# A change to a kernel

A Trainium2 kernel in raw Bass. Each change is traced through the code before it is run; then its result is given, and at the end why.

## The inputs

From the reference program:

~~~python
D_MODEL = 1024
BATCH = 1
SEQ = 512
DEPTH = 2
HEAD_DIM = 64
N_DIFF_HEADS = 8
DIFF_QK_DIM = 32
N_NA_HEADS = 8
DIFF_QK_W = N_DIFF_HEADS * 2 * DIFF_QK_DIM
DIFF_V_W = N_DIFF_HEADS * HEAD_DIM
NA_W = N_NA_HEADS * HEAD_DIM
MIX_WIDTH = DIFF_V_W + NA_W
IN_PROJ_W = 2 * DIFF_QK_W + DIFF_V_W + 3 * NA_W
GRID_W = 64
NA_WIN_H = 8
NA_WIN_W = 16
T5_BUCKETS = 32
T5_MAX_EXACT = 8
T5_MAX_DIST = 128
Q_BLOCK = 128
PEER_HEADS = 8
PEER_N_KEYS = 128
PEER_N_EXPERTS = PEER_N_KEYS * PEER_N_KEYS
PEER_KEY_DIM = 256
PEER_TOPK = 16
PEER_CHUNK = 128
LN_EPS = 1e-5
NEG_INF = -1e30
kernel_name = "hymba_diff_natten_peer_deepnorm_encoder"
_drawn_inputs = setup_inputs
def setup_inputs(seed: int = 0) -> dict:
    key = jax.random.key(seed)
    ks = jax.random.split(key, 20)
    beta = (8 * DEPTH) ** -0.25
    nrm = jax.random.normal
    x = nrm(ks[0], (BATCH, SEQ, D_MODEL), jnp.float32)
    col_scale = jnp.concatenate([jnp.ones((2 * DIFF_QK_W,), jnp.float32),
                                 jnp.full((DIFF_V_W,), beta, jnp.float32),
                                 jnp.ones((2 * NA_W,), jnp.float32),
                                 jnp.full((NA_W,), beta, jnp.float32)])
    w_in = nrm(ks[1], (DEPTH, D_MODEL, IN_PROJ_W), jnp.float32) * (D_MODEL ** -0.5) * col_scale
    w_out = nrm(ks[2], (DEPTH, MIX_WIDTH, D_MODEL), jnp.float32) * (MIX_WIDTH ** -0.5) * beta
    lam_q1 = nrm(ks[3], (DEPTH, DIFF_QK_DIM), jnp.float32) * 0.1
    lam_k1 = nrm(ks[4], (DEPTH, DIFF_QK_DIM), jnp.float32) * 0.1
    lam_q2 = nrm(ks[5], (DEPTH, DIFF_QK_DIM), jnp.float32) * 0.1
    lam_k2 = nrm(ks[6], (DEPTH, DIFF_QK_DIM), jnp.float32) * 0.1
    diff_norm_g = 1.0 + 0.02 * nrm(ks[7], (DEPTH, HEAD_DIM), jnp.float32)
    t5_bias = 0.1 * nrm(ks[8], (T5_BUCKETS, N_DIFF_HEADS), jnp.float32)
    na_rpb = 0.1 * nrm(ks[9], (DEPTH, N_NA_HEADS, 2 * NA_WIN_H - 1, 2 * NA_WIN_W - 1), jnp.float32)
    ln1_g = 1.0 + 0.02 * nrm(ks[10], (DEPTH, D_MODEL), jnp.float32)
    ln1_b = 0.02 * nrm(ks[11], (DEPTH, D_MODEL), jnp.float32)
    peer_wq = nrm(ks[12], (DEPTH, D_MODEL, PEER_HEADS * PEER_KEY_DIM), jnp.float32) * (D_MODEL ** -0.5)
    peer_keys = nrm(ks[13], (DEPTH, 2, PEER_N_KEYS, PEER_KEY_DIM // 2), jnp.float32) * ((PEER_KEY_DIM // 2) ** -0.5)
    peer_u = nrm(ks[14], (DEPTH, PEER_N_EXPERTS, D_MODEL), jnp.float32) * (D_MODEL ** -0.5)
    peer_v = nrm(ks[15], (DEPTH, PEER_N_EXPERTS, D_MODEL), jnp.float32) * beta
    ln2_g = 1.0 + 0.02 * nrm(ks[16], (DEPTH, D_MODEL), jnp.float32)
    ln2_b = 0.02 * nrm(ks[17], (DEPTH, D_MODEL), jnp.float32)
    return {"x": x, "w_in": w_in, "w_out": w_out, "lam_q1": lam_q1, "lam_k1": lam_k1,
            "lam_q2": lam_q2, "lam_k2": lam_k2, "diff_norm_g": diff_norm_g, "t5_bias": t5_bias,
            "na_rpb": na_rpb, "ln1_g": ln1_g, "ln1_b": ln1_b, "peer_wq": peer_wq,
            "peer_keys": peer_keys, "peer_u": peer_u, "peer_v": peer_v,
            "ln2_g": ln2_g, "ln2_b": ln2_b}
def setup_inputs(seed=0):
    import zlib
    import numpy as np
    out = dict(_drawn_inputs(seed))
    spreads = {}
    factors = {'na_rpb': 3.254}
    for name, (base, spread) in spreads.items():
        noise = np.random.default_rng([zlib.crc32(name.encode()), seed]).standard_normal(out[name].shape)
        drawn = base * np.exp(spread * noise) if base else spread * noise
        out[name] = __import__('jax').numpy.asarray(drawn.astype(out[name].dtype))
    for name, factor in factors.items():
        out[name] = (out[name] * factor).astype(out[name].dtype)
    return out
~~~

## The kernel

This version passes the check below. Parts that the changes do not touch are left out, as marked.

~~~python
import math
from contextlib import ExitStack
import concourse.bass as bass
from concourse import mybir
F32 = mybir.dt.float32
F32R = mybir.dt.float32r
U32 = mybir.dt.uint32
ALU = mybir.AluOpType
ACT = mybir.ActivationFunctionType
AX_X = mybir.AxisListType.X
P = 128
D = 1024
T = 512
DEPTH = 2
DC = D // P
TT = T // P
HD = 64
QK = 32
NDH = 8
NNH = 8
NH = NDH + NNH
GW = 64
GR = T // GW
WIN_H, WIN_W = 8, 16
BUCKETS, MAX_EXACT, MAX_DIST = 32, 8, 128
# ... lines 26 to 28 left out
PH = 8
NK = 128
TOPK = 16
NE = NK * NK
HK = PH * TOPK
EPS = 1e-5
ALPHA = (2 * DEPTH) ** 0.25
# ... lines 36 to 40 left out
DRS = 2 * WIN_H - 1
RPW = 2 * GW
NBR = 2 * GR - 2
UNITS = TT * NH
MAPS = 2 * NDH
PARTS = 2 * DIFF_TILES
EG = 2
NG = NK // EG
GT = 4
GU = 8
NR = 16
TD = T - P
TG = TT - 1
# ... lines 54 to 65 left out
    half = BUCKETS // 2
# ... lines 67 to 101 left out
        self.landed = [sem(f"g_landed{i}") for i in range(RING)]
# ... lines 103 to 116 left out
def add_row(nc, dve, tail, xt, base, j):
    dve.wait_ge(tail.landed[j % RING], base * (16 // RING) + (16 * (j // RING + 1) + 16 * HK // RING))
    dve.wait_ge(tail.used, base + (HK + j))
    nc.vector.scalar_tensor_tensor(xt, tail.ring[j % RING][:, :], tail.h[:, bass.ds(base + j, 1)], xt,
                                   ALU.mult, ALU.add).then_inc(tail.used, 1)
# ... lines 122 to 135 left out
class Chain:
    def __init__(self, sem, eng):
        self.sem, self.eng, self.n = sem, eng, 0
    def done(self, ins):
        self.n += 1
        ins.then_inc(self.sem, 1)
    def wait(self):
        self.eng.wait_ge(self.sem, self.n)
# ... lines 144 to 149 left out
def transpose_x(nc, x, ident, bank, xt_done):
    for n in range(2 * TT):
        tt = n // 2
        for j in range(4):
            c = 4 * (n % 2) + j
            ins = nc.tensor.transpose(bank[n][:, j * P:(j + 1) * P], x[:, tt, c * P:(c + 1) * P], ident[:, :])
        ins.then_inc(xt_done, 1)
# ... lines 157 to 161 left out
def x_low(nc, dve, bank, xh, xl, xh_done, xl_done, parts):
    for n in parts:
        _, cs, ts = x_part(n)
        dve.wait_ge(xh_done, n + 1)
        nc.vector.tensor_tensor(xl[:, cs, ts], bank[n][:, :].rearrange("p (c t) -> p c t", c=4),
                                xh[:, cs, ts].bitcast(F32), ALU.subtract).then_inc(xl_done, 1)
def norm_stats(nc, chain, xt, st, mv, pow_in, pow_asked):
    for i in range(2):
        chain.done(nc.vector.bn_stats(st[:, i, :], xt[:, i * 512:(i + 1) * 512]))
    chain.wait()
    chain.done(nc.vector.bn_aggr(mv[:, :], st[:, :, :]))
    chain.wait()
    nc.vector.tensor_scalar(pow_in, mv[:, 1:2], EPS, None, ALU.add).then_inc(pow_asked, 1)
def norm_apply(nc, dve, chain, xt, mv, g, b, pow_out, pow_done, nth):
    chain.done(nc.vector.scalar_tensor_tensor(xt, xt, mv[:, 0:1], g, ALU.subtract, ALU.mult))
    chain.wait()
    dve.wait_ge(pow_done, nth)
    chain.done(nc.vector.scalar_tensor_tensor(xt, xt, pow_out, b, ALU.mult, ALU.add))
def setup(nc, a, per):
    with ExitStack() as ctx:
# ... lines 182 to 198 left out
        def _(pool):
            nc.gpsimd.memset(per["ident"][:, :], 0.0).then_inc(zeroed, 1)
# ... lines 201 to 223 left out
def mixed_order(lead):
    diff, near = list(range(NDH)), list(range(NDH, NH))
    order, diff = diff[:lead], diff[lead:]
    while diff:
        order += [near.pop(0), diff.pop(0)]
    return order + near
def parts(scratch, s, kind, m, count, t, width):
    return at(scratch, ((s * PARTS + kind * DIFF_TILES) * P + m * QK) * T + t, [[T, QK], [QK * T, count], [1, width]])
def project(nc, l, a, per, diff, qkv, tb, lam, sem, t5_scratch, rpb_scratch, parts_scratch):
    x, ident = per["x"], per["ident"]
# ... lines 234 to 237 left out
    BANKS = 8
    IN_W = IN_BLOCKS * BW
    HB = BW // 2
    HALVES = 2 * IN_BLOCKS
    with ExitStack() as ctx:
# ... lines 243 to 258 left out
        def _(sp):
            def load(j):
                src = at(a["w_in"], l * (D * IN_W) + j * HB, [[IN_W, P], [P * IN_W, DC], [1, HB]])
                if j >= 2:
                    sp.wait_ge(lo_done, j - 1)
                sp.dma_start(raw[j % 2][:, :, :], src).then_inc(loaded[j % 2], 16)
            load(0)
            load(1)
            for i, n in enumerate(("lam_q1", "lam_k1", "lam_q2", "lam_k2")):
# ... lines 268 to 277 stand in the diff
                sp.wait_ge(part_lo, n + 1)
                sp.dma_start(at(parts_scratch, n * P * T, [[T, P], [PARTS * P * T, 2], [1, T]]),
                             stage[:, n % 2, :, :].bitcast(F32)).then_inc(part_out[n % 2], 16)
            store(0)
            store(1)
            for j in range(4, HALVES):
                load(j)
# ... lines 285 to 301 left out
        def _(act):
# ... lines 303 to 307 left out
            def move_out(j):
                for r in range(2):
# ... lines 310 to 317 left out
                    if j // 2 in (2, 5):
                        dst = qkv[j // 2][:, 2 * r:2 * r + 2, j % 2 * HB:(j % 2 + 1) * HB]
                        src = bank[n % BANKS][:, :].rearrange("p (t f) -> p t f", t=2)
                    else:
                        dst, src = qkv[j // 2][:, j % 2 * 2 + r, :], bank[n % BANKS][:, :]
                    nc.scalar.activation(dst, src, ACT.Copy, scale=scale[j // 2]).then_inc(out_done, 1)
# ... lines 324 to 334 left out
        def _(dve):
            def split(j):
                dve.wait_ge(hi_done, j + 1)
                nc.vector.tensor_tensor(wl[j % 2][:, :, :], raw[j % 2][:, :, :],
                                        wh[j % 2][:, :, :].bitcast(F32), ALU.subtract).then_inc(lo_done, 1)
# ... lines 340 to 345 left out
            for i in range(2):
                ins = nc.vector.tensor_tensor_reduce(lqk[:, 2 * i, :], lqk[:, 2 * i, :], lqk[:, 2 * i + 1, :], 1.0,
                                                     0.0, ALU.mult, ALU.add, ls[:, i:i + 1])
            ins.then_inc(lam_a, 1)
# ... lines 350 to 356 left out
            for j in range(HALVES):
# ... lines 358 to 361 left out
                if j == 2:
                    dve.wait_ge(lam_b, 1)
                    chain.done(nc.vector.tensor_tensor(ls[:, 4:5], ls[:, 3:4], ls[:, 2:3], ALU.subtract))
                    chain.wait()
                    nc.vector.tensor_tensor(ls[:, 5:6], ls[:, 4:5], lcon[:, 0:1], ALU.subtract)
        @block.tensor
        def _(pe):
            transpose_x(nc, x, ident, bank, xt_done)
            pe.wait_ge(xl_done, 2 * TT)
            for j in range(HALVES):
                pe.wait_ge(lo_done, j + 1)
                h_, l_ = wh[j % 2], wl[j % 2]
                for r in range(2):
# ... lines 375 to 380 left out
                    if j // 2 in (2, 5):
                        for t in range(2):
                            ts = slice((2 * r + t) * P, (2 * r + t + 1) * P)
                            for c in range(DC):
                                ins = three_pass(nc, out[:, t * HB:(t + 1) * HB], xh[:, c, ts], xl[:, c, ts],
                                                 h_[:, c, :], l_[:, c, :], c == 0, c == DC - 1)
                    else:
                        fs = slice(r * P, (r + 1) * P)
                        for c in range(DC):
                            ins = three_pass(nc, out[:, :], h_[:, c, fs], l_[:, c, fs], xh[:, c, :], xl[:, c, :],
                                             c == 0, c == DC - 1)
                    ins.then_inc(tile_done, 1)
def attend(nc, l, a, per, diff, qkv, tb, lam, sem, rpb_scratch, parts_scratch):
    x, ident = per["x"], per["ident"]
# ... lines 395 to 398 left out
    with ExitStack() as ctx:
        m = Mem(nc, ctx)
        nb = m.sb("na_toeplitz", [P, NNH, NBR, GW])
        wo = m.sb("w_out_half", [P, DC, D // 2])
        wo_end = tb[:, 0:DC, 0:D // 2]
        lnp = m.sb("ln1_params", [P, 2, D])
        qn = m.sb("q_na_rows", [P, 4, 2, P])
        PB = 3
# ... lines 407 to 409 left out
        z = [m.sb(f"rowsum{i}", [P, 2, NH]) for i in range(2)]
        rz = m.sb("rowsum_inv", [P, NH])
        cf = m.sb("map1_factor", [P, 2])
        cat = m.sb("heads_out", [P, NH, HD])
        ms = m.sb("heads_ms", [P, 2, NDH])
        catT = m.sb("heads_outT", [P, DC, P])
        sq = catT[:, 0:DC // 2, :].rearrange("p c (h d) -> p (c h) d", d=HD)
        st = m.sb("bn_st", [P, 2, 6])
        mv = m.sb("bn_mv", [P, 2])
        rs = m.sb("ln_rs", [P, 2])
        SB = 4
        S = [m.bank(f"S{i}") for i in range(SB)]
        Tb, Hb = m.bank("Tb"), m.bank("Hb")
        O = [m.bank(f"O{i}") for i in range(2)]
        wo_in, ln_in, placed = sem("a_wo"), sem("a_ln_in"), sem("a_placed")
        qd_in = [sem(f"a_qd_in{g}") for g in range(NDH // 2)]
        nb_in, nb_ready = [sem(f"a_nb{h}") for h in range(NNH)], sem("a_nb_ready")
        scored, maxed, expd, mixed = sem("a_scored"), sem("a_maxed"), sem("a_expd"), sem("a_mixed")
        turned, moved, summed = sem("a_turned"), sem("a_moved"), sem("a_summed")
        pow_asked, pow_done = sem("a_pow_asked"), sem("a_pow_done")
        cat_done, cat_turned, cat_moved, hid, x_done = (
            sem("a_cat"), sem("a_cat_turned"), sem("a_cat_moved"), sem("a_hid"), sem("a_x"))
# ... lines 432 to 443 stand in the diff
            return head(u) < NDH
# ... lines 445 to 458 stand in the diff
        def _(sp):
            def load_q(qt, g):
                for b in range(4):
                    sp.dma_start(qd[b * QK:(b + 1) * QK, 4 * g:4 * g + 4, :].bitcast(F32),
                                 parts(parts_scratch, b // 2, 0, 4 * g, 4, qt * P, P)).then_inc(qd_in[g], 16)
            def load_wo(dst, i):
                sp.dma_start(dst, at(a["w_out"], l * (D * D) + i * (D // 2), [[D, P], [P * D, DC], [1, D // 2]]))\
                    .then_inc(wo_in, 16)
            def unit(u):
                if u < UNITS and is_diff(u):
                    n, before = maps(u)
                    if head(u) % 2 == 1 and u + NH < UNITS:
                        sp.wait_ge(scored, before + n)
                        load_q(u // NH + 1, head(u) // 2)
                    if u == (TT - 1) * NH + LAST_DIFF[TT - 1]:
                        sp.wait_ge(maxed, before + n)
                        load_wo(wo_end, half(TT - 1, 1))
            def tail(qt, piece):
                if piece == "mul_1" and qt + 1 < TT:
                    sp.wait_ge(hid, 2 * qt + 1)
                    load_wo(wo[:, :, :], half(qt, 1))
            for g in range(NDH // 2):
                load_q(0, g)
            for h in range(NNH):
                for r in range(2):
                    src = at(rpb_scratch, (h * DRS + 1 - r) * GW * RPW + GW - 1,
                             [[RPW - 1, GW], [GW * RPW, NBR], [1, GW]])
                    sp.dma_start(nb[r * GW:(r + 1) * GW, h, :, :], src).then_inc(nb_in[h], 16)
# ... lines 487 to 493 stand in the diff
                nc.gpsimd.tensor_tensor(qn[:, g, :, :], nqT[:, g, None, qt * P:(qt + 1) * P].to_broadcast([P, 2, P]),
                                        per["halves"][:, :, None].to_broadcast([P, 2, P]), ALU.mult)\
                    .then_inc(placed, 1)
            def unit(u):
                if u + NH < UNITS and not is_diff(u) and head(u) % 2 == 1:
                    n, before = maps(u)
                    pool.wait_ge(scored, before + n)
                    place(u // NH + 1, (head(u) - NDH) // 2)
            def tail(qt, piece):
                if piece == "read_diff":
                    pool.wait_ge(pow_asked, 2 * qt + 1)
                    nc.gpsimd.tensor_tensor(ms[:, 1, :], ms[:, 0, :], per["mhalf"][:, 0:NDH],
                                            ALU.pow).then_inc(pow_done, 1)
                if piece == "stats":
                    pool.wait_ge(pow_asked, 2 * qt + 2)
                    nc.gpsimd.tensor_tensor(rs[:, 1:2], rs[:, 0:1], per["mhalf"][:, 0:1],
                                            ALU.pow).then_inc(pow_done, 1)
            for g in range(NNH // 2):
                place(0, g)
            for h in range(NNH):
                pool.wait_ge(nb_in[h], 32)
# ... lines 515 to 521 stand in the diff
                n, before = maps(u)
                for k in range(n):
                    act.wait_ge(maxed, before + k + 1)
                    ins = nc.scalar.activation(s[u % PB][:, k, :], s[u % PB][:, k, :], ACT.Exp, scale=-1.0,
                                               bias=mx[u % PB][:, k:k + 1],
                                               accum_out=z[u // NH % 2][:, k, head(u):head(u) + 1])
                ins.then_inc(expd, 1)
            def move(u):
                act.wait_ge(turned, u + 1)
                if u >= 2:
                    act.wait_ge(summed, u - 1)
                nc.scalar.copy(wT[u % 2][:, :, :].rearrange("p a b -> p (a b)"), Tb[:, :]).then_inc(moved, 1)
# ... lines 534 to 541 stand in the diff
                    act.wait_ge(cat_turned, 2 * qt + (2 - i))
# ... lines 543 to 550 stand in the diff
            def maxima(u):
                qt, h = u // NH, head(u)
                n, before = maps(u)
                if u >= PB:
                    dve.wait_ge(turned, u - PB + 1)
                for k in range(n):
# ... lines 557 to 559 left out
                    if is_diff(u):
                        bias = tb[:, h, (TT - 1 - qt) * P:(TT - 1 - qt) * P + T]
                    else:
                        bias = nb[:, h - NDH, GR - 2 - 2 * qt:2 * GR - 2 - 2 * qt, :].rearrange("p r c -> p (r c)")
                    nc.vector.tensor_tensor_reduce(s[u % PB][:, k, :], S[(before + k) % SB][:, :], bias, -1.0,
                                                   -GONE, ALU.add, ALU.min,
                                                   mx[u % PB][:, k:k + 1]).then_inc(maxed, 1)
            def mix(u):
# ... lines 568 to 570 left out
                zz, h = z[u // NH % 2], head(u)
                chain.done(nc.vector.reciprocal(cf[:, 0:1], zz[:, 1, h:h + 1]))
                chain.wait()
                chain.done(nc.vector.scalar_tensor_tensor(cf[:, 1:2], cf[:, 0:1], neglam, zz[:, 0, h:h + 1],
                                                          ALU.mult, ALU.mult))
                chain.wait()
                nc.vector.scalar_tensor_tensor(s[u % PB][:, 0, :], s[u % PB][:, 1, :], cf[:, 1:2],
                                               s[u % PB][:, 0, :], ALU.mult, ALU.add).then_inc(mixed, 1)
# ... lines 579 to 585 stand in the diff
                xt = x[:, qt, :]
                if piece in ("read_diff", "read_na"):
                    i = 0 if piece == "read_diff" else 1
                    units = NH * qt + (NH if i == 1 else LAST_DIFF[qt] + 1)
                    hs = slice(NDH * i, NDH * (i + 1))
                    dve.wait_ge(expd, units)
                    chain.done(nc.vector.reciprocal(rz[:, hs], z[qt % 2][:, 0, hs]))
                    chain.wait()
                    dve.wait_ge(summed, units)
                    ins = nc.vector.tensor_tensor(cat[:, hs, :], O[i][:, :].rearrange("p (h d) -> p h d", h=NDH),
                                                  rz[:, hs, None].to_broadcast([P, NDH, HD]), ALU.mult)
                    ins.then_inc(o_read[i], 1)
                if piece == "read_diff":
                    dve.wait_ge(o_read[0], qt + 1)
                    chain.done(nc.vector.tensor_tensor(sq, d, d, ALU.mult))
                    chain.wait()
                    chain.done(nc.vector.tensor_reduce(ms[:, 0, :], sq, AX_X, ALU.add))
                    chain.wait()
                    nc.vector.tensor_scalar(ms[:, 0, :], ms[:, 0, :], 1.0 / HD, EPS, ALU.mult,
                                            ALU.add).then_inc(pow_asked, 1)
                if piece == "gain":
                    dve.wait_ge(pow_done, 2 * qt + 1)
                    chain.done(nc.vector.tensor_tensor(d, d, ms[:, 1, :, None].to_broadcast([P, NDH, HD]), ALU.mult))
                    chain.wait()
                    nc.vector.tensor_tensor(d, d, gd[:, None, :].to_broadcast([P, NDH, HD]),
                                            ALU.mult).then_inc(cat_done, 1)
                if piece in ("add_0", "add_1"):
                    i = int(piece == "add_1")
# ... lines 614 to 627 stand in the diff
                qt, h = u // NH, head(u)
                n, before = maps(u)
                if h % 2 == 0:
                    if is_diff(u):
                        pe.wait_ge(qd_in[h // 2], 64 * (qt + 1))
                    else:
                        pe.wait_ge(placed, qt * (NNH // 2) + (h - NDH) // 2 + 1)
                for k in range(n):
                    if before + k >= SB:
                        pe.wait_ge(maxed, before + k - SB + 1)
                    out = S[(before + k) % SB]
                    if is_diff(u):
                        q, key = qd[:, 2 * h + k, :], kd[:, 2 * h + k, :]
                    else:
                        q, key = qn[:, (h - NDH) // 2, h % 2, :], nkT[:, (h - NDH) // 2, :]
                    ins = nc.tensor.matmul(out[:, :], q, key, start=True, stop=True)
                    ins.then_inc(scored, 1)
            def turn(u):
                if is_diff(u):
                    pe.wait_ge(mixed, NDH * (u // NH) + head(u) + 1)
# ... lines 648 to 651 left out
                for k in range(TT):
                    ins = nc.tensor.transpose(Tb[:, k * P:(k + 1) * P], s[u % PB][:, 0, k * P:(k + 1) * P],
                                              ident[:, :])
                ins.then_inc(turned, 1)
            def values(u):
                h = head(u)
                pe.wait_ge(moved, u + 1)
                if h % NDH == 0 and u >= NH:
                    pe.wait_ge(o_read[h // NDH], u // NH)
                v = dv if is_diff(u) else nv
                for k in range(TT):
                    ins = nc.tensor.matmul(O[h // 8][:, h % 8 * HD:(h % 8 + 1) * HD], wT[u % 2][:, k, :],
                                           v[:, k, h % 8 * HD:(h % 8 + 1) * HD], start=(k == 0), stop=(k == TT - 1))
# ... lines 665 to 676 stand in the diff
                if piece in ("turn_na", "turn_diff"):
# ... lines 678 to 684 stand in the diff
                            pe.wait_ge(x_done, 2 * qt)
# ... lines 686 to 706 stand in the diff
    SETS = 2 * TT
    BLOCKS = GB
    SPLITS = [("half", "best")] * 2 + [("half", "best", "keys")] * 6
    TILES = 2 * PH
    RANK_BITS = 8
    RANK = float(1 << RANK_BITS)
    with ExitStack() as ctx:
# ... lines 714 to 746 left out
        def _(sp):
            def load(n):
                if n < PH:
                    src = at(a["peer_wq"], l * (D * WQ_W) + n * 2 * P, [[WQ_W, P], [P * WQ_W, DC], [1, 2 * P]])
                else:
                    src = u_group(a, l, n - PH)
                if n >= 2:
                    sp.wait_ge(lo_done, n - 1)
                sp.dma_start(raw[n % 2][:, :, :], src).then_inc(loaded[n % 2], 16)
# ... lines 756 to 771 left out
        def _(act):
# ... lines 773 to 788 left out
            def move_s(n):
                act.wait_ge(s_done, n + 1)
                dst = sc[n // 2][:, :, :].rearrange("p (t f) k -> p t f k", f=2)[:, :, n % 2, :]
                nc.scalar.copy(dst, bank[4 + n % 4][:, :].rearrange("p (t k) -> p t k", t=TT)).then_inc(s_moved, 1)
# ... lines 793 to 805 left out
            for tt in range(TG):
                act.wait_ge(turned, tt + 1)
                for i in range(3):
                    ins = nc.scalar.copy(picks[i][:, tt * P:(tt + 1) * P], bank[4 + tt][:, i * P:(i + 1) * P])
                ins.then_inc(moved, 1)
        @block.vector
        def _(dve):
            chain = Chain(own, dve)
            def split(n):
                dve.wait_ge(hi_done, n + 1)
                nc.vector.tensor_tensor(wl[n % 2][:, :, :], raw[n % 2][:, :, :],
                                        wh[n % 2][:, :, :].bitcast(F32), ALU.subtract).then_inc(lo_done, 1)
            def top16(rows, src, rest, vals, idx):
                for r in range(rows):
                    chain.done(nc.vector.max(vals[:, r, 0:8], src[:, r, :]))
                chain.wait()
# ... lines 822 to 824 left out
                chain.wait()
                for r in range(rows):
                    chain.done(nc.vector.max(vals[:, r, 8:16], rest[:, r, :]))
                chain.wait()
                for r in range(rows):
                    chain.done(nc.vector.max_index(idx[:, r, 8:16], vals[:, r, 8:16], rest[:, r, :]))
                chain.wait()
# ... lines 832 to 943 left out
            def scores(n):
                pe.wait_ge(t_moved, n + 1)
                if n >= 4:
                    pe.wait_ge(s_moved, n - 3)
                for tt in range(TT):
                    ins = nc.tensor.matmul(bank[4 + n % 4][:, tt * P:(tt + 1) * P], qT[n % 2][:, tt * P:(tt + 1) * P],
                                           keys[:, n % 2, :], start=True, stop=True)
                ins.then_inc(s_done, 1)
# ... lines 952 to 960 left out
def gates(nc, l, a, per, xh, xl, picks, stream, tail, stored, hid_out, gate_scratch, hidden_scratch, sem):
# ... lines 962 to 965 left out
    TPS = 2
    ST = TPS * GU * GT
    CHUNKS = EG * DC // GU
    with ExitStack() as ctx:
        m = Mem(nc, ctx)
        A = [m.sb(f"onehot1_{i}", [P, GT, NK]) for i in range(2)]
# ... lines 972 to 987 left out
        def _(sp):
            def load(i, k):
                u_at = sp.snap(l * (NG * UW) + (i * (TPI * UW) + (NR + k) * UW))
                sp.wait_ge(u_ready, i * TPI + (GB + k - 1))
                sp.dma_start(u_raw[k % 2][:, :, :], at(a["uT"], u_at, [[DC * EG * P, P], [EG * P, DC], [1, EG * P]]))\
                    .then_inc(u_in[k % 2], 16)
# ... lines 994 to 1009 left out
        def _(dve):
            def split_u(i, k):
                dve.wait_ge(u_split, i * TPI + (GB + k + 1))
                nc.vector.tensor_tensor(u_lo[k % 2][:, :, :], u_raw[k % 2][:, :, :], u_hi[k % 2][:, :, :].bitcast(F32),
                                        ALU.subtract).then_inc(u_ready, 1)
# ... lines 1015 to 1037 left out
        def _(pe):
            def body(i, first):
                for k in range(TPI):
                    for u in range(GU):
# ... lines 1042 to 1044 left out
                        for t in range(GT):
                            ins = nc.tensor.matmul(bank[u % 4][:, t * NK:(t + 1) * NK], A[u % 2][:, t, :],
                                                   B[u % 2][:, t, :], start=True, stop=True)
                        ins.then_inc(g_done, 1)
# ... lines 1049 to 1054 left out
                        for c in range(u * CHUNKS % DC, u * CHUNKS % DC + CHUNKS):
                            ins = three_pass(nc, hb[e][:, 0:TD], u_hi[k % 2][:, c, es], u_lo[k % 2][:, c, es],
                                             xh[:, c, 0:TD], xl[:, c, 0:TD], c == 0, c == DC - 1)
                        if c == DC - 1:
                            ins.then_inc(hid_done, 1)
            iterations(pe, body)
        @block.scalar
        def _(act):
# ... lines 1063 to 1072 left out
            def body(i, first):
                for k in range(TPI):
# ... lines 1075 to 1077 left out
                    for u in range(GU):
                        act.wait_ge(g_done, i * (TPI * GU) + (k * GU + u + 1))
                        dst = stage[k // TPS][:, :, (k % TPS * GU + u) * GT:(k % TPS * GU + u + 1) * GT]
                        nc.scalar.copy(dst, bank[u % 4][:, :].rearrange("p (t b) -> p b t", t=GT)).then_inc(g_moved, 1)
# ... lines 1082 to 1085 left out
def experts(nc, l, a, per, xh, xl, stream, tail, stored, hid_out, gate_scratch, hidden_scratch, sem):
    x = per["x"]
    ST = TD // STAGES
    with ExitStack() as ctx:
# ... lines 1090 to 1094 left out
        v_hi, v_lo = zip(*[(m.sb(f"v_hi{s}", [P, EG, D], F32R), m.sb(f"v_lo{s}", [P, EG, D], F32R))
                           for s in range(2)])
        g_raw = [m.sb(f"g_raw{s}", [P, STAGES, EG, ST]) for s in range(2)]
        v_raw, v_in = [m.sb(f"v_raw{s}", [P, EG, D]) for s in range(2)], stream.v_in
        lnp = m.sb("ln2_params", [P, 2, D])
        st = m.sb("bn_st2", [P, 2, 6])
        mv = [m.sb(f"bn_mv2_{t}", [P, 2]) for t in range(TT)]
        rs = [m.sb(f"ln_rs2_{t}", [P, 2]) for t in range(TT)]
        OUTS = TG * 2
        ob = [m.bank(f"o_bank{i}") for i in range(OUTS)]
        hb = [m.bank(f"h_bank{e}") for e in range(EG)]
        u_flat = [t[:, :, :].rearrange("p c u -> p (c u)") for t in u_raw]
        h_raw = [t[:, 0:EG * TD].rearrange("p (e t) -> p e t", e=EG) for t in u_flat]
        g_view = [t[:, :, :, :].rearrange("p s e t -> p s (e t)") for t in g_raw]
        g_in = [sem(f"e_g_in{s}") for s in range(2)]
        u_in, u_split, u_ready = stream.loaded, stream.hi_done, stream.lo_done
        ln_in = sem("e_ln_in")
        v_split, v_ready = sem("e_vh"), sem("e_vl")
# ... lines 1113 to 1119 stand in the diff
        PAIRS = NS // 2
        LAST = NG // 2 - 1
        ORDER = [TG, *range(TG)]
        @block.sync
        def _(sp):
            def load_v_g(i, k, first, group, group_k):
                v_at = sp.snap(l * (NE * D) + (group * (2 * EG * D) + group_k * EG * D))
                g_at = sp.snap(group * (2 * EG * ST) + group_k * EG * ST)
                if not first:
                    sp.wait_ge(v_ready, i * 2 + (k - 1))
                sp.dma_start(v_raw[k][:, :, :], at(a["peer_v"], v_at, [[NK * D, P], [D, EG], [1, D]]))\
                    .then_inc(v_in[k], 16)
                if not first:
# ... lines 1133 to 1135 left out
            def load_u(i, k):
                u_at = sp.snap(l * (NG * UW) + (i * (2 * UW) + (NS + k) * UW))
# ... lines 1138 to 1140 left out
            def load_hidden(j, k, first=False):
# ... lines 1142 to 1144 left out
                else:
                    sp.wait_ge(w_ready, j * (2 * EG) + (NF * EG + EG * (k - 1)))
# ... lines 1147 to 1156 left out
            sp.dma_start(lnp[:, 0, :], at(a["ln2_g"], l * D, [[0, P], [1, D]])).then_inc(ln_in, 16)
            sp.dma_start(lnp[:, 1, :], at(a["ln2_b"], l * D, [[0, P], [1, D]])).then_inc(ln_in, 16)
# ... lines 1159 to 1170 left out
        def _(act):
# ... lines 1172 to 1181 left out
            def gelu(i, k, first=False):
                for e in range(EG):
                    act.wait_ge(hid_done, i * (2 * EG) + (EG * k + e + 1))
                    if not first:
                        act.wait_ge(w_ready, i * (2 * EG) + (EG * (k - 1) + e + 1))
                    nc.scalar.activation(hg[e][:, :], hb[e][:, 0:TD], ACT.Gelu).then_inc(act_done, 1)
            def split_w(i, k, first=False, hidden=False):
                if not first:
                    act.wait_ge(out_done, i * 2 + (k - 1))
                for e in range(EG):
                    act.wait_ge(gated, i * (2 * EG) + (EG * k + e + 1))
                    src = h_raw[k][:, e, :] if hidden else hg[e][:, :]
                    nc.scalar.copy(w_hi[k][e][:, :], src).then_inc(w_split, 1)
# ... lines 1195 to 1213 left out
            split_v(TURNS, 1)
            gelu(TURNS, 1)
            split_w(TURNS, 1)
            prepare(NF // 2, 0)
            with act.Fori(NF // 2, NG // 2 - 1) as i:
# ... lines 1219 to 1224 stand in the diff
            def split_u(i, k):
                dve.wait_ge(u_split, i * 2 + (EB + k + 1))
                nc.vector.tensor_tensor(u_lo[k][:, :, :], u_raw[k][:, :, :], u_hi[k][:, :, :].bitcast(F32),
                                        ALU.subtract).then_inc(u_ready, 1)
            def split_v(i, k):
                dve.wait_ge(v_split, i * 2 + (k + 1))
                nc.vector.tensor_tensor(v_lo[k][:, :, :], v_raw[k][:, :, :], v_hi[k][:, :, :].bitcast(F32),
                                        ALU.subtract).then_inc(v_ready, 1)
            def weigh(i, k, hidden=False):
# ... lines 1234 to 1236 left out
                src = [h_raw[k][:, e, :] if hidden else hg[e][:, :] for e in range(EG)]
                for e in range(EG):
                    if not hidden:
                        dve.wait_ge(act_done, i * (2 * EG) + (EG * k + e + 1))
                    by_stage = src[e].rearrange("p (s t) -> p s t", s=STAGES)
                    nc.vector.tensor_tensor(by_stage, by_stage, g_raw[k][:, :, e, :], ALU.mult).then_inc(gated, 1)
                for e in range(EG):
                    dve.wait_ge(w_split, i * (2 * EG) + (EG * k + e + 1))
                    nc.vector.tensor_tensor(w_lo[k][e][:, :], src[e], w_hi[k][e][:, :].bitcast(F32),
                                            ALU.subtract).then_inc(w_ready, 1)
# ... lines 1247 to 1249 left out
            xt = x[:, TG, :]
# ... lines 1251 to 1265 left out
            chain.done(nc.vector.tensor_scalar(xt, xt, ALPHA, None, ALU.mult))
            dve.wait_ge(tail_act, 1)
            chain.done(nc.vector.tensor_tensor(tail.h[:, :], tail.h[:, :], tail.gate[:, :], ALU.mult))
            chain.wait()
# ... lines 1270 to 1274 left out
            for j in range(A_PAIR):
                add_row(nc, dve, tail, xt, rows, j)
            rows += A_PAIR
            prepare(NF // 2, 0)
            with dve.Fori(NF // 2, LAST) as i:
                for k in range(2):
                    prepare(i + k, 1 - k)
                    for j in range(A_PAIR // 2):
                        add_row(nc, dve, tail, xt, i * A_PAIR + (rows - NF // 2 * A_PAIR), k * (A_PAIR // 2) + j)
# ... lines 1284 to 1311 stand in the diff
                gather(nc, pool, a, tail, n)
            for n, tt in enumerate(ORDER):
# ... lines 1314 to 1323 stand in the diff
                pe.wait_ge(u_ready, i * 2 + (EB + k + 1))
                for e in range(EG):
                    if not first:
                        pe.wait_ge(act_done, i * (2 * EG) + (EG * (k - 1) + e + 1))
                    es = slice(e * P, (e + 1) * P)
                    for c in range(DC):
                        ins = three_pass(nc, hb[e][:, 0:TD], u_hi[k][:, c, es], u_lo[k][:, c, es],
                                         xh[:, c, 0:TD], xl[:, c, 0:TD], c == 0, c == DC - 1)
                    ins.then_inc(hid_done, 1)
            def outputs(i, k, first=False, last=False):
                pe.wait_ge(v_ready, i * 2 + (k + 1))
                pe.wait_ge(w_ready, i * (2 * EG) + EG * (k + 1))
                for o in range(OUTS):
                    ts, ds = slice(o // 2 * P, (o // 2 + 1) * P), slice(o % 2 * 512, (o % 2 + 1) * 512)
                    for e in range(EG):
                        ins = three_pass(nc, ob[o][:, :], w_hi[k][e][:, ts], w_lo[k][e][:, ts],
                                         v_hi[k][:, e, ds], v_lo[k][:, e, ds],
                                         first and e == 0, last and e == EG - 1)
                    if last:
                        ins.then_inc(out_ready, 1)
                if not last:
                    ins.then_inc(out_done, 1)
# ... lines 1346 to 1362 left out
def build(nc, a, out):
    t5_scratch = nc.dram_tensor("t5_vectors", [NDH, P, REL], F32).ap()
    rpb_scratch = nc.dram_tensor("rpb_rows", [NNH * DRS, GW, RPW], F32).ap()
# ... lines 1366 to 1370 left out
        sem = Sems(nc, ctx)
        per = {
            "x": m.sb("x_sb", [P, TT, D]),
            "ident": m.sb("ident", [P, P]),
# ... lines 1375 to 1413 left out
def kernel(**inputs):
# ... lines 1415 to 1425 left out
    maps, aps = {}, {}
    for n, v in arrays.items():
        maps[f"in_{n}"] = v
        aps[n] = nc.dram_tensor(f"in_{n}", v.shape, mybir.dt.from_np(v.dtype), kind="ExternalInput").ap()
# ... lines 1430 to 1433 left out
~~~

## The check

Each version is built for the chip and then run in the instruction-level simulator with its race detector on. The run must end, and the outputs must be finite and agree with the reference within bounds. A version can fail by a data race, a semaphore race, a deadlock, NaN or inf, wrong values, a read of memory that it has not written, or a refusal by the build. The simulator fills memory that was never written with NaN and refuses most reads of bytes that still belong to an earlier tile.

## Change 1, to the kernel above

~~~diff
--- before.py
+++ after.py
@@ -268,10 +268,10 @@
                 sp.dma_start(lqk[:, i, :], at(a[n], l * QK, [[0, P], [1, QK]])).then_inc(par_in, 16)
             sp.dma_start(lcon[:, :], at(a["c_lam"], l * 2, [[0, P], [1, 2]])).then_inc(par_in, 16)
             sp.dma_start(gd[:, :], at(a["diff_norm_g"], l * HD, [[0, P], [1, HD]])).then_inc(par_in, 16)
+            load(2)
+            load(3)
             sp.dma_start(rpb_scratch, at(a["na_rpb"], l * (NNH * DRS * RPW), [[RPW, NNH * DRS], [0, GW], [1, RPW]]))\
                 .then_inc(rpb_copied, 16)
-            load(2)
-            load(3)
             sp.dma_start(at(t5_scratch, 0, [[NDH * REL, P], [REL, NDH], [1, REL]]),
                          per["t5_vec"][:, None, :].to_broadcast([P, NDH, REL])).then_inc(t5_stored, 16)
             def store(n):
@@ -432,12 +432,14 @@
         o_read = [sem(f"a_o_read{i}") for i in range(2)]
         own = sem("a_dve")
         block = ctx.enter_context(nc.Block("attend"))
-        LEAD = 4 if True else 2
-        ORDERS = [mixed_order(LEAD if qt == 0 else 2) for qt in range(TT)]
+        ORDERS = [list(range(NH))] * TT
         LAST_DIFF = [max(i for i, h in enumerate(o) if h < NDH) for o in ORDERS]
-        PIECES = (("read_diff", 14), ("read_na", 16), ("gain", 16), ("turn_na", 17), ("turn_diff", 19),
-                  ("mul_0", 20), ("mul_1", 21), ("add_0", 22), ("mul_2", 25), ("mul_3", 26), ("add_1", 27),
-                  ("stats", 28), ("norm", 29))
+        AHEAD, BEHIND = 3, 2
+        PE_SLOTS = {"turn_na": 20, "turn_diff": 22, "mul_0": 24, "mul_1": 25, "mul_2": 29, "mul_3": 30}
+        ACT_SLOTS = {"turn_na": 22, "turn_diff": 24}
+        DVE_SLOTS = {"read_diff": 14, "read_na": 20, "gain": 20, "add_0": 28, "add_1": 33, "stats": 33, "norm": 34}
+        POOL_SLOTS = {"read_diff": 18, "stats": 33}
+        SP_SLOTS = {"mul_1": 25}
         def head(u):
             return ORDERS[u // NH][u % NH]
         def is_diff(u):
@@ -445,14 +447,16 @@
         def maps(u):
             before = u // NH * (2 * NDH + NNH)
             return 2 if is_diff(u) else 1, before + sum(2 if h < NDH else 1 for h in ORDERS[u // NH][:u % NH])
+        def tail_bank(qt, use):
+            return (Hb, S[0], S[1], S[2])[use] if qt == TT - 1 else Hb
         def half(qt, i):
             return (qt + i) % 2
-        def with_tails(unit, tail):
-            for u in range(UNITS + NH):
-                if u <= UNITS:
+        def with_tails(unit, tail, slots):
+            for u in range(UNITS + 2 * NH):
+                if u < UNITS + BEHIND:
                     unit(u)
                 for qt in range(TT):
-                    for piece, slot in PIECES:
+                    for piece, slot in slots.items():
                         if qt * NH + slot == u:
                             tail(qt, piece)
         @block.sync
@@ -487,7 +491,7 @@
             load_wo(wo[:, :, :], half(0, 0))
             sp.dma_start(lnp[:, 0, :], at(a["ln1_g"], l * D, [[0, P], [1, D]])).then_inc(ln_in, 16)
             sp.dma_start(lnp[:, 1, :], at(a["ln1_b"], l * D, [[0, P], [1, D]])).then_inc(ln_in, 16)
-            with_tails(unit, tail)
+            with_tails(unit, tail, SP_SLOTS)
         @block.gpsimd
         def _(pool):
             def place(qt, g):
@@ -515,7 +519,7 @@
                 nc.gpsimd.tensor_tensor(nb[:, h, :, :], nb[:, h, :, :],
                                         per["mask"][:, None, :].to_broadcast([P, NBR, GW]), ALU.add)\
                     .then_inc(nb_ready, 1)
-            with_tails(unit, tail)
+            with_tails(unit, tail, POOL_SLOTS)
         @block.scalar
         def _(act):
             def exps(u):
@@ -534,8 +538,8 @@
             def unit(u):
                 if u < UNITS:
                     exps(u)
-                if u >= 1:
-                    move(u - 1)
+                if u >= BEHIND:
+                    move(u - BEHIND)
             def tail(qt, piece):
                 if piece in ("turn_na", "turn_diff"):
                     i = 0 if piece == "turn_diff" else 1
@@ -543,8 +547,8 @@
                     if qt >= 1:
                         act.wait_ge(hid, 2 * qt)
                     nc.scalar.copy(catT[:, 4 * i:4 * i + 4, :].rearrange("p a b -> p (a b)"),
-                                   Hb[:, :]).then_inc(cat_moved, 1)
-            with_tails(unit, tail)
+                                   tail_bank(qt, 1 - i)[:, :]).then_inc(cat_moved, 1)
+            with_tails(unit, tail, ACT_SLOTS)
         @block.vector
         def _(dve):
             chain = Chain(own, dve)
@@ -579,7 +583,7 @@
             def unit(u):
                 if u < UNITS:
                     maxima(u)
-                if u >= 1:
+                if 1 <= u <= UNITS:
                     mix(u - 1)
             def tail(qt, piece):
                 d = cat[:, 0:NDH, :]
@@ -614,14 +618,15 @@
                     f = half(qt, i)
                     dve.wait_ge(hid, 2 * qt + i + 1)
                     xs = x[:, qt, f * 512:(f + 1) * 512]
-                    nc.vector.scalar_tensor_tensor(xs, xs, ALPHA, Hb[:, :], ALU.mult, ALU.add).then_inc(x_done, 1)
+                    nc.vector.scalar_tensor_tensor(xs, xs, ALPHA, tail_bank(qt, 2 + i)[:, :], ALU.mult,
+                                                   ALU.add).then_inc(x_done, 1)
                 if piece == "stats":
                     dve.wait_ge(ln_in, 32)
                     dve.wait_ge(x_done, 2 * (qt + 1))
                     norm_stats(nc, chain, xt, st, mv, rs[:, 0:1], pow_asked)
                 if piece == "norm":
                     norm_apply(nc, dve, chain, xt, mv, lnp[:, 0, :], lnp[:, 1, :], rs[:, 1:2], pow_done, 2 * qt + 2)
-            with_tails(unit, tail)
+            with_tails(unit, tail, DVE_SLOTS)
         @block.tensor
         def _(pe):
             def scores(u):
@@ -665,12 +670,12 @@
                 ins.then_inc(summed, 1)
             def unit(u):
                 if u == 0:
-                    scores(0)
-                    scores(1)
-                if u + 2 < UNITS:
-                    scores(u + 2)
-                if u >= 1:
-                    values(u - 1)
+                    for first in range(AHEAD):
+                        scores(first)
+                if u + AHEAD < UNITS:
+                    scores(u + AHEAD)
+                if u >= BEHIND:
+                    values(u - BEHIND)
                 if u < UNITS:
                     turn(u)
             def tail(qt, piece):
@@ -678,7 +683,10 @@
                     i = 0 if piece == "turn_diff" else 1
                     if i == 0:
                         pe.wait_ge(cat_done, qt + 1)
-                        pe.wait_ge(cat_moved, 2 * qt + 1)
+                        if qt == TT - 1:
+                            pe.wait_ge(maxed, maps(UNITS - 1)[1] + 1)
+                        else:
+                            pe.wait_ge(cat_moved, 2 * qt + 1)
                     else:
                         pe.wait_ge(o_read[1], qt + 1)
                         if qt >= 1:
@@ -686,21 +694,21 @@
                     for k in range(4):
                         f = 4 * i + k
                         src = cat[:, 2 * f:2 * f + 2, :].rearrange("p h d -> p (h d)")
-                        ins = nc.tensor.transpose(Hb[:, k * P:(k + 1) * P], src, ident[:, :])
+                        ins = nc.tensor.transpose(tail_bank(qt, 1 - i)[:, k * P:(k + 1) * P], src, ident[:, :])
                     ins.then_inc(cat_turned, 1)
                 if piece in ("mul_0", "mul_1", "mul_2", "mul_3"):
                     i, part = divmod(int(piece[-1]), 2)
                     pe.wait_ge(wo_in, 16 * (qt + i + 1))
                     if i == 0:
                         pe.wait_ge(cat_moved, 2 * qt + 2)
-                    else:
+                    elif qt < TT - 1:
                         pe.wait_ge(x_done, 2 * qt + 1)
                     for c in range(4 * part, 4 * part + 4):
-                        ins = nc.tensor.matmul(Hb[:, :], catT[:, c, :], (wo_end if (qt, i) == (TT - 1, 1) else wo)[:, c, :],
+                        ins = nc.tensor.matmul(tail_bank(qt, 2 + i)[:, :], catT[:, c, :], (wo_end if (qt, i) == (TT - 1, 1) else wo)[:, c, :],
                                                start=(c == 0), stop=(c == DC - 1))
                     if part == 1:
                         ins.then_inc(hid, 1)
-            with_tails(unit, tail)
+            with_tails(unit, tail, PE_SLOTS)
 def route(nc, l, a, per, xh, xl, picks, stream, tail, hidden_scratch, sem):
     x, ident, iota = per["x"], per["ident"], per["iota"]
     WQ_W = PH * 2 * P
@@ -1113,7 +1121,8 @@
         hid_done, act_done, gated, w_split, w_ready = (sem("e_hid"), sem("e_gelu"), sem("e_gated"), sem("e_wh"),
                                                        sem("e_wl"))
         out_done, out_ready, own, tail_act = sem("e_out"), sem("e_out_ready"), sem("e_dve"), sem("e_tail_gelu")
-        pow_asked, pow_done, scaled = sem("e_pow_asked"), sem("e_pow"), sem("e_scaled")
+        pow_asked, pow_done = sem("e_pow_asked"), sem("e_pow")
+        centred, squared = sem("e_centred"), sem("e_squared")
         block = ctx.enter_context(nc.Block("experts"))
         NF = NG - NS
         TURNS = NF // 2 - 1
@@ -1219,6 +1228,12 @@
                 for k in range(2):
                     prepare(i + k, 1 - k)
             prepare(NG // 2 - 1, 1)
+            act.wait_ge(w_ready, EG * NG)
+            for n in range(1, TT):
+                tt = ORDER[n]
+                act.wait_ge(centred, n)
+                nc.scalar.activation(u_flat[0][:, 0:D], x[:, tt, :], ACT.Square, bias=mv[tt][:, 0:1],
+                                     accum_out=mv[tt][:, 1:2]).then_inc(squared, 1)
         @block.vector
         def _(dve):
             chain = Chain(own, dve)
@@ -1284,28 +1299,38 @@
             assert rows + (LAST - NF // 2) * A_PAIR == HK
             prepare(LAST, 1)
             dve.wait_ge(ln_in, 32)
-            def finish(tt):
-                n, xt = ORDER.index(tt), x[:, tt, :]
-                if n == TT - 1:
-                    norm_apply(nc, dve, chain, xt, mv[tt], lnp[:, 0, :], lnp[:, 1, :], rs[tt][:, 1:2], pow_done, TT)
-                else:
-                    dve.wait_ge(pow_done, n + 1)
-                    chain.done(nc.vector.tensor_scalar(xt, xt, mv[tt][:, 0:1], rs[tt][:, 1:2],
-                                                       ALU.subtract, ALU.mult))
-                    chain.wait()
-                    nc.vector.tensor_tensor(xt, xt, lnp[:, 0, :], ALU.mult).then_inc(scaled, 1)
+            def finish(n):
+                tt = ORDER[n]
+                xt, off = x[:, tt, :], (mv[tt][:, 0:1], ALU.subtract) if tt == TG else (mv[tt][:, 0:1], ALU.add)
+                chain.done(nc.vector.scalar_tensor_tensor(xt, xt, off[0], lnp[:, 0, :], off[1], ALU.mult))
+                chain.wait()
+                dve.wait_ge(pow_done, n + 1)
+                chain.done(nc.vector.scalar_tensor_tensor(xt, xt, rs[tt][:, 1:2], lnp[:, 1, :], ALU.mult, ALU.add))
+            def sums(n):
+                tt = ORDER[n]
+                for i in range(2):
+                    dve.wait_ge(out_ready, 2 * tt + i + 1)
+                    xs = x[:, tt, i * 512:(i + 1) * 512]
+                    chain.done(nc.vector.scalar_tensor_tensor(xs, xs, ALPHA, ob[2 * tt + i][:, :], ALU.mult, ALU.add,
+                                                              accum_out=st[:, n % 2, i:i + 1]))
+                chain.wait()
+                nc.vector.tensor_scalar(mv[tt][:, 0:1], st[:, n % 2, 0:1], st[:, n % 2, 1:2], -1.0 / D,
+                                        ALU.add, ALU.mult).then_inc(centred, 1)
+                dve.wait_ge(centred, n)
+            def spread(n):
+                tt = ORDER[n]
+                dve.wait_ge(squared, n)
+                nc.vector.tensor_scalar(rs[tt][:, 0:1], mv[tt][:, 1:2], 1.0 / D, EPS, ALU.mult,
+                                        ALU.add).then_inc(pow_asked, 1)
             dve.wait_ge(tail.used, 2 * HK)
-            for n, tt in enumerate(ORDER):
-                if tt < TG:
-                    for o in (2 * tt, 2 * tt + 1):
-                        dve.wait_ge(out_ready, o + 1)
-                        xs = x[:, tt, o % 2 * 512:(o % 2 + 1) * 512]
-                        chain.done(nc.vector.scalar_tensor_tensor(xs, xs, ALPHA, ob[o][:, :], ALU.mult, ALU.add))
-                    chain.wait()
-                norm_stats(nc, chain, x[:, tt, :], st, mv[tt], rs[tt][:, 0:1], pow_asked)
-                if n >= 1:
-                    finish(ORDER[n - 1])
-            finish(ORDER[-1])
+            norm_stats(nc, chain, x[:, TG, :], st, mv[TG], rs[TG][:, 0:1], pow_asked)
+            finish(0)
+            for n in range(1, TT):
+                sums(n)
+                if n >= 2:
+                    finish(n - 1)
+                spread(n)
+            finish(TT - 1)
         @block.gpsimd
         def _(pool):
             for n in range(RING, 2 * HK):
@@ -1314,10 +1339,6 @@
                 pool.wait_ge(pow_asked, n + 1)
                 nc.gpsimd.tensor_tensor(rs[tt][:, 1:2], rs[tt][:, 0:1], per["mhalf"][:, 0:1],
                                         ALU.pow).then_inc(pow_done, 1)
-                if n >= 1:
-                    xt = x[:, ORDER[n - 1], :]
-                    pool.wait_ge(scaled, n)
-                    nc.gpsimd.tensor_tensor(xt, xt, lnp[:, 1, :], ALU.add)
         @block.tensor
         def _(pe):
             def hidden(i, k, first=False):
~~~

### Trace

1. The hunks, in order.
 - project, SP: `load(2)`, `load(3)` move ahead of the `rpb_scratch` DMA (`raw`, `loaded`, `lo_done`).
 - attend, orders: every query tile runs heads 0..15 in sequence; `AHEAD=3`, `BEHIND=2`; each engine gets its own slot table; `tail_bank` uses Hb, S[0], S[1], S[2] on the last tile.
 - SP, Pool, ACT, DVE, PE: `unit` depths, `with_tails(..., slots)`, banks and waits in the tail pieces (`Tb`, `wT`, `Hb`, `catT`, `wo_in`, `cat_moved`, `x_done`, `hid`).
 - experts: `scaled` goes; `centred` and `squared` come; ACT does `Square` into `u_flat[0]`; DVE gets `sums`, `spread`, a new `finish`; Pool loses its add of `lnp[:, 1, :]`.

2. Project. `load(2)` waits `lo_done` 1 and `load(3)` waits 2. The parameter DMAs for `par_in` are already issued before them, so DVE's lambda work is not starved by the move. The same waits stood before the t5 DMA. Only the rpb copy is later. No cycle appears in the printed lines.

3. Pipeline depth at the start. PE unit 0 issues scores 0, 1, 2 (maps 0..5), then scores(3) (maps 6, 7). Map 7 reuses S[3] and waits `maxed` 7-4+1 = 4, which maxima(1) gives. Then turn(0) needs `mixed` 1, given by mix(0) in DVE unit 1. DVE unit 3 runs maxima(3), which needs `turned` 1. PE unit 1's scores(4) needs `maxed` 6, from maxima(2). No cycle.

4. Middle and end. PE unit u issues values(u-2), needing `moved` u-1: move(u-2) in ACT unit u, after exps(u). Exps(u) needs maxima(u), which needs `turned` u-2, from PE unit u-3. move(u-2) needs `summed` u-3, i.e. values(u-4) from PE unit u-2. This closes. With UNITS = 64, units 64 and 65 issue values and moves 62 and 63; mix is bounded by `u <= UNITS`; the last slot is 48+34 = 82, below 96.

5. O banks. PE values(16) in unit 18 waits `o_read[0]` 1; DVE does `read_diff` of tile 0 at 14, after `summed` 8. values(24) in unit 26 waits `o_read[1]` 1; `read_na` is at 20. Both close.

6. Now the DVE tail order across tiles. `read_diff` of tile 1 falls at 16+14 = 30. Tile 0's `add_0` is at 28, `add_1` and `stats` at 33, `norm` at 34. Before the change `add_1` was at 27 and `stats` at 28, ahead of 30. So DVE now starts tile 1's `read_diff` before tile 0's `add_1` and `stats`. Two things depend on that order: `catT` and `pow_asked`.

7. `catT`. `sq = catT[:, 0:DC // 2, :]`, and `read_diff` writes `nc.vector.tensor_tensor(sq, d, d, ALU.mult)`. PE's `mul_2` of tile 0 is i=1, part=0, so it reads `catT[:, c, :]` for c = 0..3, at PE slot 29. Is the DVE write ordered after that read? DVE's wait for it was `dve.wait_ge(hid, 2 * qt + i + 1)` with value 2, in `add_1`, now at 33. Before its write at 30 DVE holds `hid` 1 only (from `add_0`).
 The other waits: `expd` 24; `summed` 24, met by values(23) in PE unit 25; `turned` 28 in maxima(30), met by turn(27) in PE unit 27; the scores of unit 30 are issued in PE unit 27; `o_read[0]` 2 is DVE's own. All come from PE work earlier than slot 29. In addition `mul_2` waits for `wo_in` 32, whose DMA SP issues only after `hid` 1. Nothing orders `mul_2`'s read of chunks 0..3 with the DVE write. PE has no wait on the squares either. This is an unordered read and write of the same SBUF bytes, and it recurs for tiles 2 and 3.

8. `pow_asked`. DVE increments: `read_diff` tile 0 gives 1, `read_diff` tile 1 (u=30) gives 2, `stats` tile 0 (u=33) gives 3. Pool at slot 33 runs `stats` of tile 0 with `pool.wait_ge(pow_asked, 2 * qt + 2)`, value 2. That is met by tile 1's `read_diff`, not by `norm_stats`. Pool then reads `rs[:, 0:1]`, which DVE writes three units later with nothing between them. In the first layer those bytes may be unwritten at that time. Pool's unit waits are on `scored` for odd near units up to 31, which do not imply DVE's `stats`. A second unordered pair, on `rs`.

9. Could Pool's slot 18 for `read_diff` repair this? Pool's `read_diff` of tile 1 is at 34, after its `stats` of tile 0 at 33, so Pool's own order is tile 0 stats first. DVE's order is the reverse. The counts disagree, so step 8 stands.

10. `wo_in`. SP's `wo_end` load stands at u = 48 + LAST_DIFF = 55. Tile 2's `mul_1` load of `wo` stands at 32+25 = 57, after it. PE's `mul_2` of tile 2 waits 16*(2+1+1) = 64. The loads before are the initial one, tiles 0 and 1, and `wo_end`: 64 with the tile 2 load not landed. Formerly the tile 2 load was at 53 and `wo_end` at 61. So this wait may pass on the wrong DMA while `wo` is being rewritten. The Trainium skill, on DMA, also warns that two DMAs in flight sharing one semaphore can satisfy each other's thresholds. This fault comes much later, near unit 57.

11. Last-tile banks. `turn_diff` writes S[0] after `maxed` maps(63)[1]+1 = 95+1 = 96, so all score banks are read. `mul_0` and `mul_1` use S[1], `mul_2` and `mul_3` S[2]; add_0 and add_1 read `tail_bank(qt, 2+i)`, the same banks, after `hid`. This closes.

12. Experts. `sums(n)` writes `st[:, n % 2, 0:2]`, chained before `mv[tt][:, 0:1]` = -mean; `centred` n gates the ACT `Square` with that bias, and `squared` gates `spread`. `finish(n)` adds the negative mean for non-TG tiles, subtracts the mean for TG. x is rewritten by `finish(n)` only after `spread(n)` waited `squared` n. ACT's scratch `u_flat[0]` is taken after `w_ready` EG*NG = 128. Pool's removed add is folded into `finish`. No fault seen.

13. Weighing. Steps 7 and 8 are met first, around unit 30 of the first layer, and follow from missing ordering rather than timing. Step 10 comes later. An unwritten `rs` read is a rival symptom, but both faults are unordered accesses to SBUF, and the `catT` pair starts earlier. The forecast is a data race, on `catT` between DVE's squares and PE's `mul_2`, or on `rs` between DVE and Pool.

Verdict before the run: it fails with a data race (chance of passing: 3 in 100).

### Result

The version read memory that it had not written, or went out of bounds.

~~~text
RuntimeError: Attempt to read data for sbuf tensor ln_rs (id: 56) accessed memory that's uninitialized
~~~

## Trying a fix

Step 8 found it: `ln_rs` (id 56) is likely `rs`, whose column 0 Pool reads unwritten. Moving DVE's `read_diff` to slot 18, behind the preceding tile's `norm`, also cures step 7. Step 10's `wo_end` load must follow tile 2's `wo` load and `hid` 6.

~~~diff
--- before.py
+++ after.py
@@ -438,5 +438,5 @@
         PE_SLOTS = {"turn_na": 20, "turn_diff": 22, "mul_0": 24, "mul_1": 25, "mul_2": 29, "mul_3": 30}
         ACT_SLOTS = {"turn_na": 22, "turn_diff": 24}
-        DVE_SLOTS = {"read_diff": 14, "read_na": 20, "gain": 20, "add_0": 28, "add_1": 33, "stats": 33, "norm": 34}
+        DVE_SLOTS = {"read_diff": 18, "read_na": 20, "gain": 20, "add_0": 28, "add_1": 33, "stats": 33, "norm": 34}
         POOL_SLOTS = {"read_diff": 18, "stats": 33}
         SP_SLOTS = {"mul_1": 25}
@@ -475,11 +475,13 @@
                         sp.wait_ge(scored, before + n)
                         load_q(u // NH + 1, head(u) // 2)
-                    if u == (TT - 1) * NH + LAST_DIFF[TT - 1]:
-                        sp.wait_ge(maxed, before + n)
-                        load_wo(wo_end, half(TT - 1, 1))
             def tail(qt, piece):
                 if piece == "mul_1" and qt + 1 < TT:
                     sp.wait_ge(hid, 2 * qt + 1)
                     load_wo(wo[:, :, :], half(qt, 1))
+                    if qt == TT - 2:
+                        n, before = maps((TT - 1) * NH + LAST_DIFF[TT - 1])
+                        sp.wait_ge(hid, 2 * qt + 2)
+                        sp.wait_ge(maxed, before + n)
+                        load_wo(wo_end, half(TT - 1, 1))
             for g in range(NDH // 2):
                 load_q(0, g)
~~~

Tile 1's `read_diff` falls at 34, after tile 0's `norm`, so `pow_asked` counts agree and `hid` 2 precedes the squares. PE's `values(16)` in unit 18 waits for DVE slot 18, whose inputs come from earlier PE units, so no cycle appears. SP has no later work to block. `wo_in` 64 then means tile 2's load. Remaining risks are left-out waits and the untried `accum_out` sums in `experts`. Chance of passing: 80 in 100.

The patched version passed the check.

The pass confirms the patched version as a whole; it was not run on a chip. The slot change cures the false count and also orders the squares after `mul_2`. No run tested the `wo_in` hunk alone. It gives up the early `wo_end` load, which now waits for `hid` 6; a separate semaphore for `wo_end` would mend the count without that wait. `read_diff` gives up its earlier slot. The try calls `ln_rs` only likely `rs`; the printed line `rs = m.sb("ln_rs", [P, 2])` in `attend` settles it.

## Why change 1 failed

The deciding rule is that a counting wait does not know which piece raised the count, so each wait value on `pow_asked` must be the place of its piece in DVE's order of increments. It comes from the code. Before the change, slots 28 for `stats` and 14 for `read_diff` kept it, since 28 precedes 16+14 = 30.

The refusal of an unwritten read comes from the check. The false count holds on a chip too: where Pool reads before DVE writes, it raises leftover bytes to a power, and `norm_apply`, admitted by `pow_done` 2, scales tile 0 with the result (not run).

The trace in hindsight. Step 8 found the real fault, but step 13 ranked it wrongly: it put the `catT` pair first because it "starts earlier", and treated the unwritten read as a mere "rival symptom".

Two printed facts pointed to the unwritten read. The stated check refuses reads of unwritten memory. And Pool's last unit wait before slot 33 is `scored` for unit 31, which PE issues in unit 28. DVE, after its `read_diff` at 30, still has `maxima` of units 31 to 33, `add_1` and its `hid` wait to do, so Pool's first `ln_rs` read likely comes before the write.

The `catT` pair of step 7 and the `wo_in` fault of step 10 also lack an order in the printed lines. The patched version orders both, but neither was reported by a run.

To carry over. When slot tables move pieces that share one counting semaphore, list the increments in the producer's new order across neighbouring tiles and match each wait value to the piece it means. If a wait is met early by the wrong piece, check whether the bytes then read have ever been written before calling it a race.
